# A change to a kernel

A Trainium2 kernel in raw Bass for eight cores. Each change is traced through the code before it is run; then its result is given, and at the end why.

## The inputs

From the reference program:

~~~python
D_MODEL = 1024
BATCH = 8
SEQ = 2048
DEPTH = 2
DEC_BATCH = 128
DEC_SEQ = 1
PAST_LEN = 16384
D_MIX = D_MODEL
D_A = 3 * D_MIX // 8
D_C = 3 * D_MIX // 8
D_B = D_MIX - D_A - D_C
POOL_WINDOWS = (2, 4, 8, 16)
N_POOL_GROUPS = len(POOL_WINDOWS)
POOL_GROUP_DIM = D_B // N_POOL_GROUPS
POOL_STATE = max(POOL_WINDOWS) - 1
CONV_A_WIDTH = 31
CONV_C_WIDTH = 3
D_IN = 2 * D_A + D_B + 3 * D_C
D_FF = 4 * D_MODEL
D_PLE = 256
EPS = 1e-6
def setup_inputs(seed: int = 0) -> dict:
    key = jax.random.key(seed)
    ks = jax.random.split(key, 32)
    f32 = jnp.float32
    nrm = lambda k, shape, s: jax.random.normal(k, shape, f32) * s
    return {
        "x_prompt": nrm(ks[0], (BATCH, SEQ, D_MODEL), 1.0),
        "x_sample": nrm(ks[1], (DEC_BATCH, DEC_SEQ, D_MODEL), 1.0),
        "state_conv_a": nrm(ks[2], (DEPTH, DEC_BATCH, CONV_A_WIDTH - 1, D_A), 1.0),
        "state_pool": nrm(ks[3], (DEPTH, DEC_BATCH, POOL_STATE, D_B), 1.0),
        "state_conv_c": nrm(ks[4], (DEPTH, DEC_BATCH, CONV_C_WIDTH - 1, D_C), 1.0),
        "p_prompt": nrm(ks[5], (DEPTH, BATCH, SEQ, D_PLE), 1.0),
        "p_sample": nrm(ks[6], (DEPTH, DEC_BATCH, DEC_SEQ, D_PLE), 1.0),
        "norm_mix_g": 1.0 + nrm(ks[7], (DEPTH, D_MODEL), 0.05),
        "w_in": nrm(ks[8], (DEPTH, D_MODEL, D_IN), D_MODEL ** -0.5),
        "conv_a_w": nrm(ks[9], (DEPTH, CONV_A_WIDTH, D_A), CONV_A_WIDTH ** -0.5),
        "conv_a_b": nrm(ks[10], (DEPTH, D_A), 0.02),
        "ln_a_g": 1.0 + nrm(ks[11], (DEPTH, D_A), 0.05),
        "ln_a_b": nrm(ks[12], (DEPTH, D_A), 0.02),
        "pool_w": nrm(ks[13], (DEPTH, N_POOL_GROUPS, POOL_GROUP_DIM, POOL_GROUP_DIM), POOL_GROUP_DIM ** -0.5),
        "pool_scale": 1.0 + nrm(ks[14], (DEPTH, D_B), 0.1),
        "conv_c_w": nrm(ks[15], (DEPTH, CONV_C_WIDTH, D_C), CONV_C_WIDTH ** -0.5),
        "w_out": nrm(ks[16], (DEPTH, D_MIX, D_MODEL), D_MIX ** -0.5),
        "norm_mlp_g": 1.0 + nrm(ks[17], (DEPTH, D_MODEL), 0.05),
        "w_up": nrm(ks[18], (DEPTH, D_MODEL, D_FF), D_MODEL ** -0.5),
        "w_down": nrm(ks[19], (DEPTH, D_FF, D_MODEL), D_FF ** -0.5),
        "norm_ple_g": 1.0 + nrm(ks[20], (DEPTH, D_MODEL), 0.05),
        "w_ple_gate": nrm(ks[21], (DEPTH, D_MODEL, D_MODEL), D_MODEL ** -0.5),
        "w_ple_proj": nrm(ks[22], (DEPTH, D_PLE, D_MODEL), D_PLE ** -0.5),
        "final_norm_g": 1.0 + nrm(ks[23], (D_MODEL,), 0.05),
    }
~~~

## The kernel

This version passes the check below. Parts that the changes do not touch are left out, as marked.

~~~python
import numpy as np
from contextlib import ExitStack
import concourse.bass as bass
import concourse.mybir as mybir
from concourse.bass_utils import run_bass_kernel_spmd
F32 = mybir.dt.float32
BF16 = mybir.dt.bfloat16
ALU = mybir.AluOpType
AF = mybir.ActivationFunctionType
AX = mybir.AxisListType
NCORES = 8
D = 1024
# ... lines 13 to 15 left out
SEGW = 1040
# ... lines 17 to 20 left out
DEPTH = 2
EPS = 1e-6
WIN = (2, 4, 8, 16)
NSLOT = 8
NSQ = 3
NQ, NDM = 24, 5
# ... lines 27 to 29 left out
P_CAB, P_LNG, P_LNB, P_PSC, P_CCW, P_QB, P_QG, P_QH, NPARAM = 56, 62, 68, 74, 78, 96, 144, 192, 240
class Tile:
    def __init__(self, idx, seg, li, s0, ph, ns=0):
        self.idx, self.li, self.s0, self.ph, self.ns = idx, li, s0, ph, ns
        self.lo, self.wp = s0 * 128, ph * 128
        self.w, self.h0 = self.wp + ns, seg * 1024 + s0 * 128
SEG_TILES = [
    [Tile(0, 0, 0, 0, 4), Tile(1, 0, 1, 4, 4)],
    [Tile(2, 1, 0, 0, 3), Tile(3, 1, 1, 3, 3), Tile(4, 1, 2, 6, 2, NS_TOK)],
]
PASSES = [(l, seg) for l in range(DEPTH) for seg in range(2)]
LAST = len(PASSES) - 1
def phase_order(ph, n, tiles, s_tail=0, r_head=0):
# ... lines 43 to 50 left out
def pass_steps(n):
    l, seg = PASSES[n]
    tiles = SEG_TILES[seg]
    main = phase_order("out", 8, tiles, r_head=OUT_HEAD)
    main += phase_order("up", 32, tiles, r_head=UP_HEAD)
    for ph, m, t in phase_order("down", 8, tiles, s_tail=1):
# ... lines 57 to 62 left out
    after = [[] for _ in range(len(main) + 1)]
    def later(i, lag):
        cols = lag * 512
# ... lines 66 to 72 left out
    for i, (ph, m, t) in enumerate(main):
        if ph in norm_of and (ph != "ple" or n == LAST):
# ... lines 75 to 90 left out
    nx = [(c, t) for t in norm_tiles(n) for c in range(8)]
# ... lines 92 to 97 left out
    after[ends] += [("norm", "nx", 0, t) for t in norm_tiles(n)]
# ... lines 99 to 106 left out
        out += extra
# ... lines 108 to 121 stand in the diff
    rows = [("np", "ple", c, t) for t in past for c in range(8)]
# ... lines 123 to 137 left out
    def inc(self, name, *key, by=1):
        self.now[name] = self.now.get(name, 0) + by
        self.made[(name,) + key] = self.now[name]
        return self.sem(name), by
    def dma(self, name, *key):
        return self.inc(name, *key, by=16)
# ... lines 144 to 148 left out
    def wait_ge(self, name, *key):
        v = self.marks.value((name,) + key)
        if self.past.get(name, 0) < v:
            self.eng.wait_ge(self.marks.sem(name), v)
            self.past[name] = v
def h_label(kind, n, c, t):
# ... lines 155 to 157 left out
        return "h", "down", n, c, t.idx
# ... lines 159 to 165 stand in the diff
        self.nc = bass.Bass("TRN2", target_bir_lowering=False)
        self.es = ExitStack()
        self.counted = counted
    def dram_in(self, name, shape):
        return self.nc.dram_tensor(name, list(shape), F32, kind="ExternalInput").ap()
    def dram_out(self, name, shape):
        return self.nc.dram_tensor(name, list(shape), F32, kind="ExternalOutput").ap()
    def sb(self, name, shape, dt):
        return self.es.enter_context(self.nc.sbuf_tensor(name, list(shape), dt))
    def declare(self):
        di, do = self.dram_in, self.dram_out
        self.xt = di("xt", [128, 8, TP])
        self.pt = di("pt", [DEPTH, 128, 2, TP])
        self.prm = di("prm", [128, NPARAM])
# ... lines 180 to 186 stand in the diff
            "w_in": di("w_in", [DEPTH, 17, 128, 1024]), "w_out": di("w_out", [DEPTH, 8, 128, 1024]),
# ... lines 188 to 200 left out
    def alloc(self):
        nc, sb = self.nc, self.sb
        self.M = Marks(nc, self.es, self.counted)
        self.H = sb("H", [128, 8, TP], F32)
        self.N = sb("N", [128, 8, SEGW], BF16)
        self.R = sb("R", [128, 32 * SEGW], BF16)
        self.HID = self.R[:, :].rearrange("p (c t) -> p c t", c=32)
        at = {"R": 0}
        def carve(home, shape, dt, lo=None):
            n = 1
            for s in shape:
                n *= s
            if lo is None:
                lo = at[home]
                at[home] = (lo + n * (4 if dt == F32 else 2) + 31) // 32 * 32
                assert at[home] <= 32 * SEGW * 2, (home, at[home])
            hi = lo + n * (4 if dt == F32 else 2)
            v = self.R[:, lo // 2:hi // 2]
            if dt == F32:
                v = v.bitcast(F32)
            if len(shape) == 2:
                v = v.rearrange("p (a b) -> p a b", a=shape[0])
# ... lines 223 to 235 stand in the diff
        self.V = carve("R", [10, 128], F32)
# ... lines 237 to 239 left out
        self.STU = carve("R", [2, 32], F32)
        self.STV = carve("R", [3, 18], F32)
        self.SCC = carve("R", [3, NS_TOK, 2], F32)
        self.FQ = [self.N[:, 4 + i // 2, (i % 2) * 512:(i % 2) * 512 + 512] for i in range(8)]
        self.PPL = self.N[:, 0:4, 0:512].rearrange("p i (k c) -> p i k c", k=4)
        self.WS = [sb("WS%d" % i, [128, 8, 128], BF16) for i in range(NSLOT)]
        self.DG = sb("DG", [128, NQ, NDM, 128], BF16)
# ... lines 247 to 250 left out
        self.WT = self.PT[:, :, :].rearrange("p c t -> p (c t)")[:, 0:NQ * NDM * 8 * 2].bitcast(F32)
# ... lines 252 to 256 left out
        self.PRM = sb("PRM", [128, NPARAM], F32)
        self.LNH = sb("LNH", [128, 12], F32)
        self.CST = sb("CST", [128, 8], F32)
        self.MSK = sb("MSK", [128, 16], F32)
        self.ONF = sb("ONF", [128, 128], F32)
        self.ONB = sb("ONB", [128, 128], BF16)
        self.BKF = sb("BKF", [128, 128], F32)
        self.BKB = sb("BKB", [128, 128], BF16)
        self.PW = sb("PW", [128, DEPTH, 2, 128], BF16)
        self.INVW = sb("INVW", [128, 2], F32)
        self.INVC = sb("INVC", [128, 2, 8, 2], F32)
        self.FIX = sb("FIX", [128, 8, 2], F32)
        self.RS = sb("RS", [128, SEGW], F32)
        self.ACC = self.RS[:, 0:512].rearrange("p (q m) -> p q m", q=4)
        self.SQ = [sb("SQ%d" % i, [128, 512], BF16) for i in range(NSQ)]
        stat = self.SQ[0][:, :].bitcast(F32)
        self.M2, self.RSTD = stat[:, 0:128], stat[:, 128:256]
        small = self.SQ[1][:, :].bitcast(F32)
        self.YAS = small[:, 0:48].rearrange("p (a b) -> p a b", a=3)
        self.TAS = small[:, 48:96].rearrange("p (a b) -> p a b", a=3)
# ... lines 277 to 283 stand in the diff
        self.bank_of = {}
# ... lines 285 to 291 stand in the diff
                i = len(of) % size
# ... lines 293 to 299 stand in the diff
                    sig(("glu", n, m, t.idx), ("glu", n, m, t.idx))
# ... lines 301 to 307 stand in the diff
                elif what == "gate":
# ... lines 309 to 319 left out
    def mix_order(self, n):
        seg = PASSES[n][1]
        tiles = SEG_TILES[seg]
# ... lines 323 to 325 left out
        if n == 0:
# ... lines 327 to 336 stand in the diff
        return self.UTW[n == 0][0:2]
# ... lines 338 to 354 left out
    def pe_program(self):
        nc, M = self.nc, self.M
        pe = Side(M, nc.tensor)
        holder, rest, slots, open_ = [None] * 8, list(range(8)), {}, {}
        def bank(key, freed_by, keep=False):
# ... lines 360 to 377 left out
        def project(key, freed_by, i, rhs, cols, order=range(8), k0=0):
# ... lines 379 to 385 left out
        def side_by_side(groups, rhs, cols, ks, part):
            for key, freed_by, i in groups if part != "last" else []:
                open_[key] = bank(key, freed_by)
            for at, k in enumerate(ks):
                moving = rhs(k)
                for key, freed_by, i in groups:
                    end = part != "first" and at == len(ks) - 1
                    ins = nc.tensor.matmul(open_[key][:, 0:cols], self.slot(i)[:, k, :], moving,
                                           start=(part != "last" and at == 0), stop=end)
                    if end:
                        ins.then_inc(*M.inc("mm", *key))
                        self.wdone[i] = key
        def sums(kind, n, c, t):
            at = self.sum_count.get((kind, n, t.idx), 0)
            self.sum_count[(kind, n, t.idx)] = at + 1
            if at == 0:
                if kind == "mlp":
                    freed_by = "lnv", kind, n, t.idx
                elif kind == "fin" or n == LAST and kind == "nx":
                    freed_by = "fo", kind, n, 7, t.idx
                else:
                    freed_by = "n", kind, n, 7, t.idx
                bank(("ss", kind, n, t.idx), freed_by, keep=True)
            pb = self.PB[self.bank_of[("ss", kind, n, t.idx)]]
            added = kind in POOLED and n >= 0
            if added:
                pe.wait_ge("pooled", kind, n, c, t.idx)
# ... lines 413 to 419 stand in the diff
        def give_back(kind, n, t):
            rest.append(self.bank_of[("ss", kind, n, t.idx)])
# ... lines 422 to 427 stand in the diff
            elif what in ("nm", "np") and m == 7:
                give_back(kind, n - 1, t)
            elif what == "a":
# ... lines 431 to 436 stand in the diff
            elif what == "u":
                us = [(("u", n, i, t.idx), ("us", n, i, t.idx), weight("w_in", n, 6 + i)) for i in range(2 if n == 0 else 0)]
# ... lines 439 to 454 stand in the diff
                for dm in range(NDM):
# ... lines 456 to 458 left out
        def ln_sums(n, g):
            if g == 0:
# ... lines 461 to 475 stand in the diff
                ins = nc.tensor.matmul(self.PB[self.bank_of[("ln_q", n)]][:, 0:128], self.BKB[:], self.YSQ[:, q, :],
# ... lines 477 to 490 left out
        def pool_map(n, tiles):
            for i in range(2):
                for t in tiles:
                    pb = bank(("pool", n, i, t.idx), ("mix_b", n, i, t.idx))
# ... lines 495 to 501 stand in the diff
                for t in SEG_TILES[PASSES[n][1]]:
                    gate(n, m, t, False)
        def mixing(n, seg):
            tiles = SEG_TILES[seg]
# ... lines 506 to 537 left out
        def out_rows(n, t):
            def rows(k):
                if k < 3:
                    pe.wait_ge("mix_a%d" % k, n)
                    if t.ns:
                        pe.wait_ge("mix_as", n, k)
                elif k < 5:
# ... lines 545 to 551 stand in the diff
            def groups(tile):
# ... lines 553 to 558 left out
                        side_by_side(groups(tile), out_rows(n, tile), tile.w, MIX_ORDER[:5], "first")
                side_by_side(groups(t), out_rows(n, t), t.w, MIX_ORDER[5:], "last")
            elif m == 0:
                side_by_side(groups(t), out_rows(n, t), t.w, MIX_ORDER, "all")
        def up(n, m, t):
            def rows(k):
                pe.wait_ge("np", n, k, t.idx)
                return self.N[:, k, t.lo:t.lo + t.w]
# ... lines 567 to 586 left out
            def rows(k):
                pe.wait_ge("n", "ple", n, k, t.idx)
                return self.NP[:, k, t.lo:t.lo + t.w]
# ... lines 590 to 633 left out
        for n, (l, seg) in enumerate(PASSES):
# ... lines 635 to 642 left out
    def act_program(self):
        nc, M = self.nc, self.M
        act = Side(M, nc.scalar)
        def psum(*key):
            act.wait_ge("mm", *key)
            return self.PB[self.bank_of[key]]
        def ring(bufs, of, key):
            i, held = of[key]
            if held is not None:
# ... lines 652 to 658 stand in the diff
            r = self.root(kind, n, t)
            act.wait_ge("sum", kind, n, self.sum_end[(kind, n, t.idx)], t.idx)
            pb = self.PB[self.bank_of[("ss", kind, n, t.idx)]]
            nc.scalar.activation(r, pb[:, 0:t.w], AF.Ln, bias=self.CST[:, 0:1]).then_inc(*M.inc("lnv", kind, n, t.idx))
            act.wait_ge("lnv", kind, n, t.idx)
            nc.scalar.activation(r, r, AF.Exp, scale=-1.0 if kind == "mlp" else -0.5).then_inc(*M.inc("rs", kind, n, t.idx))
        warmed = [0]
        def warm(func):
            if warmed[0]:
                act.wait_ge("warm", warmed[0])
            warmed[0] += 1
            nc.scalar.activation(self.CST[:, 4:5], self.CST[:, 1:2], func).then_inc(*M.inc("warm", warmed[0]))
        def u_copy(n, i, t):
            pb = psum("u", n, i, t.idx)
            ins = nc.scalar.copy(self.u_rows(n)[i][:, t.s0:t.s0 + t.ph, 2:130], pb[:, 0:t.wp].rearrange("p (s m) -> p s m", s=t.ph))
# ... lines 674 to 688 stand in the diff
            for q in range(j * 8, j * 8 + 8):
                ins = nc.scalar.activation(self.YQ[:, q, :], self.YQ[:, q, :], AF.Identity, bias=self.col(P_QH + l * 24 + q),
                                           scale=self.col(P_QG + l * 24 + q))
# ... lines 692 to 695 left out
            nc.scalar.activation(self.T[:], self.YQ[:, j * 8:j * 8 + 8, :], AF.Tanh).then_inc(*M.inc("th", n, j))
# ... lines 697 to 708 left out
        def mixing(n, l, seg):
            for what, j, t in self.mix_order(n):
# ... lines 711 to 714 left out
                elif what == "c":
                    cc = ring(self.SIG, self.sig_of, ("cc", n, j, t.idx))
                    nc.scalar.copy(cc[:, 0:t.w], psum("cc", n, j, t.idx)[:, 0:t.w]).then_inc(*M.inc("cc", n, j, t.idx))
                elif what == "gate":
# ... lines 719 to 724 stand in the diff
                    silu_samples(n, l)
# ... lines 726 to 732 stand in the diff
                square(kind, n, m, t)
            elif what == "norm":
                inverse(kind, n, t)
            elif what == "out":
                act.wait_ge("h", "out", n, m, t.idx)
                nc.scalar.activation(self.N[:, m, t.lo:t.lo + t.w], self.H[:, m, t.h0:t.h0 + t.w], AF.Copy,
                                     scale=self.gain("mlp", n, m)).then_inc(*M.inc("np", n, m, t.idx))
            elif what == "up":
# ... lines 741 to 743 left out
                pb = self.PB[self.bank_of[("up", n, m, t.idx)]]
# ... lines 745 to 761 stand in the diff
                    s = ring(self.SIG, self.sig_of, ("glu", n, m, t.idx))
                    nc.scalar.activation(s[:, 0:t.w], pb[:, 0:t.w], AF.Tanh, scale=0.5).then_inc(*M.inc("sg", n, m, t.idx))
                elif what == "u":
# ... lines 765 to 770 stand in the diff
    def dve_program(self):
        nc, M = self.nc, self.M
        dve = Side(M, nc.vector)
        def psum(*key):
            dve.wait_ge("mm", *key)
            return self.PB[self.bank_of[key]]
# ... lines 777 to 785 left out
        def normed(kind, n, c, t):
            buf = self.N if kind == "nx" else self.NP
            if kind == "nx":
                dve.wait_ge(*h_label(kind, n, c, t))
# ... lines 790 to 805 stand in the diff
            dve.wait_ge("sg", n, j, t.idx)
            av = psum("av", n, j, t.idx)
            if PASSES[n][1] == 1:
                nc.vector.scalar_tensor_tensor(
                    self.STA[:, j, t.s0 * 4:(t.s0 + t.ph) * 4].rearrange("p (s m) -> p s m", s=t.ph),
                    s[:, 0:t.wp].rearrange("p (s m) -> p s m", s=t.ph)[:, :, 124:128], 1.0,
                    av[:, 0:t.wp].rearrange("p (s m) -> p s m", s=t.ph)[:, :, 124:128], op0=ALU.add, op1=ALU.mult)
# ... lines 813 to 820 stand in the diff
            chained(nc.vector.scalar_tensor_tensor(self.YAS[:, j, :], self.STA[:, j, 32:48], self.CAWT[:, j, 30:31],
# ... lines 822 to 862 left out
        def samples_centred(n):
            dve.wait_ge("m2_s", n)
            mean = psum("ln_ss", n)[:, 0:16]
            nc.vector.scalar_tensor_tensor(self.LNS[:, 1, :], psum("ln_qs", n)[:, 0:16], float(D) / DA, self.LNS[:, 0, :],
                                           op0=ALU.mult, op1=ALU.subtract).then_inc(*M.inc("var_s", n))
# ... lines 868 to 873 left out
                                    ).then_inc(*M.inc("xn_s", n))
# ... lines 875 to 894 stand in the diff
                chained(ins)
                chained(nc.vector.tensor_tensor(self.FIX[:], sums[:, :, 2:4], self.INVC[:, i, :, :], op=ALU.mult))
                ins = nc.vector.tensor_tensor(out[:, :, 0:2], self.FIX[:], u[:, :, 2:4], op=ALU.subtract)
            ins.then_inc(*M.inc("pld", n, i))
# ... lines 899 to 906 left out
        def conv_c(n, l, seg, j):
# ... lines 908 to 920 left out
            if seg == 1:
# ... lines 922 to 925 left out
                ins = nc.vector.scalar_tensor_tensor(a, v0, w0, a, op0=ALU.mult, op1=ALU.add)
# ... lines 927 to 933 stand in the diff
            g = self.SIG[self.sig_of[("ple", n, m, t.idx)][0]][:, 0:t.w]
# ... lines 935 to 939 left out
            nc.vector.scalar_tensor_tensor(h, g, 0.5, h, op0=ALU.mult, op1=ALU.add).then_inc(*M.inc("h", "ple", n, m, t.idx))
# ... lines 941 to 944 left out
        def mixing(n, l, seg):
# ... lines 946 to 954 stand in the diff
                if n > 0 and g < len(SEG_TILES[1 - seg]):
# ... lines 956 to 963 stand in the diff
# ... lines 964 to 974 left out
# ... lines 975 to 980 stand in the diff
            for t in tiles[1:]:
# ... lines 982 to 1035 left out
        nc.vector.tensor_scalar(self.PRM[:, P_QG:NPARAM], self.PRM[:, P_QG:NPARAM], 0.5, None, op0=ALU.mult).then_inc(*M.inc("halves"))
        past(0, 0)
        for n, (l, seg) in enumerate(PASSES):
            if n > 0:
                past(n, seg)
            for what, kind, m, t in A_STEPS[n]:
# ... lines 1042 to 1054 left out
                if n == 0 and what == "nm" and m == 7 and t is SEG_TILES[0][0]:
                    dve.wait_ge("blk_in")
                    chained(nc.vector.tensor_scalar(self.MSK[:], self.MSK[:], 0.5, None, op0=ALU.mult))
                    nc.vector.tensor_scalar(self.BKB[:], self.BKF[:], 1.0 / D, None, op0=ALU.mult)
# ... lines 1059 to 1066 stand in the diff
    def pool_program(self):
        nc, M = self.nc, self.M
        pool = Side(M, nc.gpsimd)
        count = [0]
        def load(i):
            name, n, at = self.worder[i]
            if i >= NSLOT:
                pool.wait_ge("mm", *self.wdone[i - NSLOT])
            k = 4 if name == "w_pp" else 8
            nc.gpsimd.dma_start(out=self.WS[i % NSLOT][:, 0:k, :],
                                in_=self.wd[name][PASSES[n][0], at].rearrange("p (k n) -> p k n", k=k)
                                ).then_inc(*M.dma("w%d" % (i % NSLOT), i))
# ... lines 1079 to 1115 left out
            nc.gpsimd.tensor_copy(t4[0:64, :, 2:130], t2[0:64, :, 2:130]).then_inc(*M.inc("tw", n, i))
        def add_conv(n):
            pool.wait_ge("yq", n, 1)
            chained(nc.gpsimd.tensor_tensor(self.ACC, self.YQ[:, 0:4, :], self.YQ[:, 4:8, :], op=ALU.add))
            for g in (2, 3):
                pool.wait_ge("yq", n, g)
                chained(nc.gpsimd.tensor_tensor(self.ACC, self.ACC, self.YQ[:, g * 4:g * 4 + 4, :], op=ALU.add))
            pool.wait_ge("yq", n, 4)
            nc.gpsimd.tensor_tensor(self.ACC, self.ACC, self.YQ[:, 16:20, :], op=ALU.add).then_inc(*M.inc("ln_acc", n))
# ... lines 1125 to 1139 left out
        for n in range(LAST + 1):
            behind = 0
            for what, kind, m, t in STEPS[n]:
                if what in ("out", "up"):
# ... lines 1144 to 1156 stand in the diff
        begin = [self.worder.index(("w_in", n, 6)) for n in range(LAST + 1)]
        for i in range(NSLOT, len(self.worder)):
            name, n, at = self.worder[i]
            if name == "w_down" and at == 24:
                load_p(n)
            if name == "w_down" and at == 8 and n == LAST:
                pool.wait_ge("mm", "up", n, 31, SEG_TILES[PASSES[n][1]][-1].idx)
                for k in range(4):
                    nc.gpsimd.dma_start(out=self.PPL[:, k, :, :], in_=self.wd["w_pp"][PASSES[n][0], k].rearrange("p (k n) -> p k n", k=4)
# ... lines 1166 to 1171 stand in the diff
                if i == self.worder.index(("w_in", conv, 11)) + NSLOT:
# ... lines 1173 to 1176 left out
    def sp_program(self):
# ... lines 1178 to 1193 stand in the diff
            sp.wait_ge("ym", n, j)
# ... lines 1195 to 1201 stand in the diff
            nc.sync.dma_start(out=self.npp[l], in_=self.STU[:, :, 0:16]).then_inc(*M.dma("so_out", n, 2))
            nc.sync.dma_start(out=self.npn[l], in_=self.STU[:, :, 16:32]).then_inc(*M.dma("so_out", n, 3))
            sp.wait_ge("stv", n, 2)
# ... lines 1205 to 1215 stand in the diff
            if seg == 1:
                sp.wait_ge("mm", "down", n - 1, 7, SEG_TILES[0][-1].idx)
                nc.sync.dma_start(out=self.SCC[:], in_=self.scct[l]).then_inc(*M.dma("st_in", n))
# ... lines 1219 to 1226 stand in the diff
                nc.sync.dma_start(out=self.nap[l], in_=self.STA[:, :, 0:32]).then_inc(*M.dma("so_out", n, 0))
                nc.sync.dma_start(out=self.nan[l], in_=self.STA[:, :, 32:48]).then_inc(*M.dma("so_out", n, 1))
            for j in range(3):
                shuffle_back(n, j)
            if n == 0:
                sp.wait_ge("mm", "cb", 0, 2, SEG_TILES[0][-1].idx)
# ... lines 1233 to 1302 left out
    prm = np.concatenate([chunks(norm_mix_g, 8), chunks(norm_mlp_g, 8), chunks(norm_ple_g, 8), chunks(f(final_norm_g)[None], 8),
                          chunks(conv_a_b, 3), chunks(ln_a_g, 3), chunks(ln_a_b, 3), chunks(pool_scale, 2),
                          chunks(f(conv_c_w).reshape(DEPTH * 3, DC), 3), blocks(conv_a_b), blocks(ln_a_g), blocks(ln_a_b)], axis=1)
# ... lines 1306 to 1342 left out
    def rows(a):
        a = np.asarray(a).transpose(0, 3, 2, 1)
        return a.reshape(DEPTH, a.shape[1], -1)
# ... lines 1346 to 1358 left out
~~~

## The check

Each version is built for the chip and then run in the instruction-level simulator with its race detector on. The run must end, and the outputs must be finite and agree with the reference within bounds. A version can fail by a data race, a semaphore race, a deadlock, NaN or inf, wrong values, a read of memory that it has not written, or a refusal by the build. The simulator fills memory that was never written with NaN and refuses most reads of bytes that still belong to an earlier tile.

## Change 1, to the kernel above

~~~diff
--- before.py
+++ after.py
@@ -108,14 +108,16 @@
     return out, after[-1]
 def first_steps():
     t_a, t_b = SEG_TILES[0]
-    def squares(t):
-        return [("sq", "nx", c, t) for c in range(8)]
+    def sq(t, *cs):
+        return [("sq", "nx", c, t) for c in cs]
+    def sums(t, *cs):
+        return [("sum", "nx", c, t) for c in cs]
     def rest(t):
-        return [("sum", "nx", c, t) for c in range(8)] + [("norm", "nx", 0, t)] + [("nm", "nx", c, t) for c in range(8)]
-    out = [s for c in range(8) for s in (("sq", "nx", c, t_a), ("sum", "nx", c, t_a))] + rest(t_a)[8:]
-    out += [("u", "", i, t_a) for i in range(2)] + [("a", "", 0, t_a)] + squares(t_b)[:NSQ] + [("a", "", j, t_a) for j in (1, 2)]
-    out += [s for c in range(8) for s in ([("sq", "nx", c, t_b)] if c >= NSQ else []) + [("sum", "nx", c, t_b)]] + rest(t_b)[8:]
-    return out + [("u", "", i, t_b) for i in range(2)] + [("a", "", j, t_b) for j in range(3)]
+        return [("norm", "nx", 0, t)] + [("nm", "nx", c, t) for c in range(8)]
+    out = [s for c in range(8) for s in sq(t_a, c) + sums(t_a, c)] + rest(t_a)
+    out += [("u", "", i, t_a) for i in range(2)] + [("a", "", 0, t_a)] + sq(t_b, 0, 1) + [("a", "", 1, t_a)] + sq(t_b, 2, 3, 4)
+    out += [("a", "", 2, t_a)] + sq(t_b, 5, 6, 7) + sums(t_b, *range(8)) + rest(t_b)
+    return out + [("a", "", j, t_b) for j in range(3)] + [("u", "", i, t_b) for i in range(2)]
 def later_steps(n):
     tiles, past = SEG_TILES[PASSES[n][1]], SEG_TILES[PASSES[n - 1][1]]
     out = [("u", "", 0, t) for t in tiles] + TAIL[n - 1] + [("u", "", 1, t) for t in tiles]
@@ -159,7 +161,7 @@
     if kind == "fin":
         return "h", "ple", n, c, t.idx
     if n + 1 <= 1:
-        return ("x_in%d" % c, t.idx) if t.idx == 0 else ("x_in_t%d" % t.idx,)
+        return ("x_in%d" % c, t.idx) if t.idx < 2 else ("x_in_t%d" % t.idx,)
     return "h", "ple", n - 1, c, t.idx
 class Builder:
     def __init__(self, counted):
@@ -180,7 +182,7 @@
         self.caw = di("caw", [128, DEPTH, 3, 31])
         self.wt = di("wt", [DEPTH, 128, NQ * NDM * 8])
         self.blk = di("blk", [128, 128]); self.msk = di("msk", [128, 16])
-        self.gd = self.nc.dram_tensor("gd", [LAST + 1, 3, 128 * 1024], BF16).ap()
+        self.gd = self.nc.dram_tensor("gd", [LAST + 1, 3, 128 * 8 * 132], BF16).ap()
         self.yd = self.nc.dram_tensor("yd", [LAST + 1, 3, 128 * 1024], BF16).ap()
         self.pw = di("pw", [128, DEPTH, 2, 128])
         self.wd = {
@@ -223,13 +225,14 @@
             if len(shape) == 3:
                 v = v.rearrange("p (a b c) -> p a b c", a=shape[0], b=shape[1])
             return v
-        self.MIX = carve("R", [8, SEGW], BF16)
+        self.GLU = carve("R", [3, 8, 132], BF16)
+        early = at["R"] = self.mix_at(8) * 2
         self.NP = carve("R", [8, SEGW], BF16)
         sums = at["R"]
-        early = 8 * SEGW * 2
         self.UTW = {first: [carve("R", [8, 130], F32, lo=(early if first else sums) + i * 4160) for i in range(4)]
                     for first in (True, False)}
         self.YQ = carve("R", [NQ, 128], F32)
+        self.XQ = [carve("R", [512], BF16, lo=sums + i * 1024) for i in range(12)]
         self.YM = carve("R", [NQ, 128], BF16, lo=at["R"])
         self.YSQ = carve("R", [NQ, 128], BF16)
         self.GQ = carve("R", [NQ, 4 + 128], BF16, lo=at["R"])
@@ -277,7 +280,7 @@
         self.LNS = small[:, 128:160].rearrange("p (a b) -> p a b", a=2)
         self.SMT = small[:, 160:192].rearrange("p (a b) -> p a b", a=2)
         self.YSS = self.SQ[1][:, 384:432].rearrange("p (a b) -> p a b", a=3)
-        self.GC = sb("GC", [128, NQ, 4], BF16)
+        self.GC = sb("GC", [128, 3, 8, 4], BF16)
         self.VC = sb("VC", [128, 3, 2], F32)
         self.UC = sb("UC", [128, 2, 8, 2], F32)
         self.PB = [self.es.enter_context(nc.psum_tensor("pb%d" % i, [128, 512], F32)) for i in range(8)]
@@ -285,7 +288,7 @@
         self.worder, self.wdone = [], {}
         self.rings()
     def rings(self):
-        self.sig_of, self.sq_of, self.fin_of = {}, {}, {}
+        self.sig_of, self.sq_of, self.fin_of, self.first_of = {}, {}, {}, {}
         def ring(of, size):
             held = [None] * size
             def put(key, freed_by):
@@ -293,7 +296,7 @@
                 of[key] = (i, held[i])
                 held[i] = freed_by
             return put
-        sig, sq, fin = ring(self.sig_of, 2), ring(self.sq_of, NSQ), ring(self.fin_of, 8)
+        sig, sq, fin, first = ring(self.sig_of, 2), ring(self.sq_of, NSQ), ring(self.fin_of, 8), ring(self.first_of, 12)
         for n, (l, seg) in enumerate(PASSES):
             for what, kind, m, t in A_STEPS[n]:
                 if what == "a":
@@ -301,7 +304,7 @@
                 elif what == "gate":
                     sig(("ple", n - 1, m, t.idx), ("h", "ple", n - 1, m, t.idx))
                 elif what == "sq":
-                    sq((kind, n - 1, m, t.idx), ("sum", kind, n - 1, m, t.idx))
+                    first((kind, n - 1, m, t.idx), ("sum", kind, n - 1, m, t.idx))
             for what, j, t in self.mix_order(n):
                 if what == "c":
                     sig(("cc", n, j, t.idx), ("v", n, j, t.idx))
@@ -327,10 +330,15 @@
             out[4:4] = [("c", 0, t) for t in tiles]
             out += [("ln", 0, None), ("silu", 0, None)]
         else:
-            out += [("c", 0, tiles[0]), ("ln", 0, None)] + [("c", 0, t) for t in tiles[1:]] + [("silu", 0, None)]
+            out += [("c", 0, tiles[0]), ("ln", 0, None)] + [("c", 0, t) for t in tiles[1:]]
+            out += ([("ln_s", 0, None)] if seg else []) + [("silu", 0, None)]
         out += [("c", 1, tiles[0]), ("silu", 1, None)] + [("c", 1, t) for t in tiles[1:]] + [("silu", 2, None)]
         out += [("silu_s", 0, None)] if seg else []
         return out + [("c", 2, t) for t in tiles] + [("pool", 0, None)] + gates(2, 3, 4, 5)
+    def mix_at(self, k):
+        return k * SEGW if k < 3 else 3 * 8 * 132 + (k - 3) * SEGW
+    def mix(self, k):
+        return self.R[:, self.mix_at(k):self.mix_at(k) + SEGW]
     def slot(self, i):
         return self.WS[i % NSLOT] if i >= 0 else self.WX[-1 - i]
     def u_rows(self, n):
@@ -413,7 +421,10 @@
             else:
                 pe.wait_ge("sq", kind, n, c, t.idx)
             key = (kind, n, c, t.idx)
-            q = self.FQ[self.fin_of[key][0]] if kind == "fin" else self.SQ[self.sq_of[key][0]]
+            if n < 0:
+                q = self.XQ[self.first_of[key][0]]
+            else:
+                q = self.FQ[self.fin_of[key][0]] if kind == "fin" else self.SQ[self.sq_of[key][0]]
             nc.tensor.matmul(pb[:, 0:t.w], self.ONB[:], q[:, 0:t.w],
                              start=(at == 0), stop=(at == 7 or added)).then_inc(*M.inc("sum", kind, n, c, t.idx))
             self.sum_end[(kind, n, t.idx)] = c
@@ -422,6 +433,11 @@
         def mix_rows(n, t):
             pe.wait_ge("n", "nx", n - 1, 7, t.idx)
             return lambda k: self.N[:, k, t.lo:t.lo + t.w]
+        def fresh_rows(t):
+            def rows(k):
+                pe.wait_ge("n", "nx", -1, k, t.idx)
+                return self.N[:, k, t.lo:t.lo + t.w]
+            return rows
         def a_step(n, what, kind, m, t):
             if what == "sum":
                 sums(kind, n - 1, m, t)
@@ -431,6 +447,9 @@
                 sg, sv = weight("w_in", n, 3 + m), weight("w_in", n, m)
                 ag = ("ag", n, m, t.idx), ("sg", n, m, t.idx), sg
                 av = ("av", n, m, t.idx), ("glu", n, m, t.idx), sv
+                if n == 0 and m == 0 and t is SEG_TILES[0][1]:
+                    side_by_side([ag, av], fresh_rows(t), t.w, range(8), "all")
+                    return
                 rhs = mix_rows(n, t)
                 project(*ag, rhs, t.w)
                 project(*av, rhs, t.w)
@@ -439,16 +458,12 @@
                 if n > 0:
                     project(("u", n, m, t.idx), ("us", n, m, t.idx), weight("w_in", n, 6 + m), mix_rows(n, t), t.w)
                 elif m == 0:
-                    def rows(k):
-                        pe.wait_ge("n", "nx", n - 1, k, t.idx)
-                        return self.N[:, k, t.lo:t.lo + t.w]
-                    side_by_side(us, rows, t.w, range(8), "all")
+                    side_by_side(us, fresh_rows(t), t.w, range(8), "all")
             elif what == "gate":
                 gate(n - 1, m, t, False)
         def conv(n, g):
             pb = bank(("conv", n, g), ("yq", n, g))
             pe.wait_ge("diag", PASSES[n][0], g // 2)
-            pe.wait_ge("glu_past", n)
             pe.wait_ge("gq%d" % (g // 2), n)
             for a in range(4):
                 q = g * 4 + a
@@ -461,15 +476,11 @@
                 bank(("ln_s", n), ("xm", n, 2), keep=True)
                 bank(("ln_q", n), ("var", n), keep=True)
             pe.wait_ge("ysq", n, g)
-            if n > 0 and g == 5:
+            if g == 5:
                 pe.wait_ge("ln_acc", n)
-            rows = [self.YQ[:, q, :] for q in range(g * 4, g * 4 + 4)]
-            if n > 0:
-                rows = [self.ACC[:, a, :] for a in range(4)] + rows if g == 5 else []
-            for a, row in enumerate(rows):
-                ins = nc.tensor.matmul(self.PB[self.bank_of[("ln_s", n)]][:, 0:128], self.BKF[:], row,
-                                       start=(a == 0 and (n > 0 or g == 0)), stop=(g == 5 and a == len(rows) - 1))
-            if g == 5:
+                for a in range(8):
+                    row = self.ACC[:, a, :] if a < 4 else self.YQ[:, 16 + a, :]
+                    ins = nc.tensor.matmul(self.PB[self.bank_of[("ln_s", n)]][:, 0:128], self.BKF[:], row, start=(a == 0), stop=(a == 7))
                 ins.then_inc(*M.inc("mm", "ln_s", n))
             for a in range(4):
                 q = g * 4 + a
@@ -495,7 +506,7 @@
                     pe.wait_ge("pld", n, i)
                     if t.ns:
                         pe.wait_ge("pls", n, i)
-                    nc.tensor.matmul(pb[:, 0:t.w], self.PW[:, PASSES[n][0], i, :], self.MIX[:, 3 + i, t.lo:t.lo + t.w],
+                    nc.tensor.matmul(pb[:, 0:t.w], self.PW[:, PASSES[n][0], i, :], self.mix(3 + i)[:, t.lo:t.lo + t.w],
                                      start=True, stop=True).then_inc(*M.inc("mm", "pool", n, i, t.idx))
         def gates(n, *ms):
             for m in ms if n >= 0 else []:
@@ -545,7 +556,7 @@
                     pe.wait_ge("mix_b", n, k - 3, t.idx)
                 else:
                     pe.wait_ge("mix_c", n, k - 5, t.idx)
-                return self.MIX[:, k, t.lo:t.lo + t.w]
+                return self.mix(k)[:, t.lo:t.lo + t.w]
             return rows
         def out(n, m, t):
             tiles = SEG_TILES[PASSES[n][1]]
@@ -652,7 +663,10 @@
                 act.wait_ge(*held)
             return bufs[i]
         def square(kind, n, c, t):
-            q = ring(*((self.FQ, self.fin_of) if kind == "fin" else (self.SQ, self.sq_of)), (kind, n, c, t.idx))
+            if n < 0:
+                q = ring(self.XQ, self.first_of, (kind, n, c, t.idx))
+            else:
+                q = ring(*((self.FQ, self.fin_of) if kind == "fin" else (self.SQ, self.sq_of)), (kind, n, c, t.idx))
             act.wait_ge(*h_label(kind, n, c, t))
             nc.scalar.activation(q[:, 0:t.w], self.H[:, c, t.h0:t.h0 + t.w], AF.Square).then_inc(*M.inc("sq", kind, n, c, t.idx))
         def inverse(kind, n, t):
@@ -674,15 +688,21 @@
             if t.ns:
                 ins = nc.scalar.copy(self.STU[:, i, 16:32], pb[:, t.wp:t.w])
             ins.then_inc(*M.inc("us", n, i, t.idx))
+        def ln_root(n, sfx, rstd):
+            act.wait_ge("var" + sfx, n)
+            nc.scalar.activation(rstd, rstd, AF.Ln, bias=self.CST[:, 0:1]).then_inc(*M.inc("lnvar" + sfx, n))
+            act.wait_ge("lnvar" + sfx, n)
+            nc.scalar.activation(rstd, rstd, AF.Exp, scale=-0.5).then_inc(*M.inc("rstd" + sfx, n))
         def ln(n, seg):
             warm(AF.Ln)
-            for sfx, bank, m2, rstd, cols in (("", "ln_s", self.M2, self.RSTD, 128),
-                                              ("_s", "ln_ss", self.LNS[:, 0, :], self.LNS[:, 1, :], 16))[:1 + seg]:
-                nc.scalar.activation(m2, psum(bank, n)[:, 0:cols], AF.Square).then_inc(*M.inc("m2" + sfx, n))
-                act.wait_ge("var" + sfx, n)
-                nc.scalar.activation(rstd, rstd, AF.Ln, bias=self.CST[:, 0:1]).then_inc(*M.inc("lnvar" + sfx, n))
-                act.wait_ge("lnvar" + sfx, n)
-                nc.scalar.activation(rstd, rstd, AF.Exp, scale=-0.5).then_inc(*M.inc("rstd" + sfx, n))
+            nc.scalar.activation(self.M2, psum("ln_s", n)[:, 0:128], AF.Square).then_inc(*M.inc("m2", n))
+            ln_root(n, "", self.RSTD)
+            if seg == 1:
+                nc.scalar.activation(self.LNS[:, 0, :], psum("ln_ss", n)[:, 0:16], AF.Square).then_inc(*M.inc("m2_s", n))
+            else:
+                warm(AF.Tanh)
+        def ln_samples(n):
+            ln_root(n, "_s", self.LNS[:, 1, :])
             warm(AF.Tanh)
         def silu(n, l, j):
             act.wait_ge("xn", n, j)
@@ -719,6 +739,8 @@
                     ple_tanh(n - 1, j, t)
                 elif what == "ln":
                     ln(n, seg)
+                elif what == "ln_s":
+                    ln_samples(n)
                 elif what == "silu":
                     silu(n, l, j)
                 elif what == "silu_s":
@@ -726,7 +748,7 @@
                 elif what == "pool":
                     for i in range(2):
                         for tt in SEG_TILES[seg]:
-                            nc.scalar.activation(self.MIX[:, 3 + i, tt.lo:tt.lo + tt.w], psum("pool", n, i, tt.idx)[:, 0:tt.w],
+                            nc.scalar.activation(self.mix(3 + i)[:, tt.lo:tt.lo + tt.w], psum("pool", n, i, tt.idx)[:, 0:tt.w],
                                                  AF.Copy, scale=self.col(P_PSC + l * 2 + i)).then_inc(*M.inc("mix_b", n, i, tt.idx))
         def step(n, what, kind, m, t):
             if what == "sq":
@@ -745,17 +767,21 @@
                 nc.scalar.activation(self.HID[:, m, t.lo:t.lo + t.w], pb[:, 0:t.w], AF.Square).then_inc(*M.inc("hid", n, m, t.idx))
             elif what in ("ple", "gate"):
                 ple_tanh(n if what == "ple" else n - 1, m, t)
-        act.wait_ge("prm_in")
+        t = SEG_TILES[0][0]
+        for c in range(1, 8, 2):
+            nc.scalar.dma_start(out=self.H[:, c, t.h0:t.h0 + t.w], in_=self.xt[:, c, t.h0:t.h0 + t.w]).then_inc(*M.dma("x_in%d" % c, 0))
+        nc.scalar.dma_start(out=self.PRM[:], in_=self.prm).then_inc(*M.dma("prm_in"))
         act.wait_ge("consts")
         nc.scalar.activation(self.CST[:, 2:3], self.CST[:, 1:2], AF.Ln).then_inc(*M.inc("table"))
-        act.wait_ge("halves")
         for n, (l, seg) in enumerate(PASSES):
             for what, kind, m, t in A_STEPS[n]:
                 if what == "sq":
                     square(kind, n - 1, m, t)
                 elif what == "norm":
+                    if n == 0 and t.li:
+                        warm(AF.Ln)
                     inverse(kind, n - 1, t)
-                    if n > 0 and t is SEG_TILES[PASSES[n - 1][1]][-1]:
+                    if n == 0 or t is SEG_TILES[PASSES[n - 1][1]][-1]:
                         warm(AF.Tanh)
                 elif what == "a":
                     pb = psum("ag", n, m, t.idx)
@@ -765,6 +791,8 @@
                     u_copy(n, m, t)
                 elif what == "gate":
                     ple_tanh(n - 1, m, t)
+            if n == 0:
+                act.wait_ge("halves")
             mixing(n, l, seg)
             for s in STEPS[n] + (TAIL[n] if n == LAST else []):
                 step(n, *s)
@@ -790,16 +818,18 @@
             scaled(kind, n, c, t, buf[:, c, t.lo:t.lo + t.w]).then_inc(*M.inc("n", kind, n, c, t.idx))
         def final(kind, n, c, t):
             scaled(kind, n, c, t, self.H[:, c, t.h0:t.h0 + t.w]).then_inc(*M.inc("fo", kind, n, c, t.idx))
-        def build_diag(l, j):
-            nc.vector.tensor_tensor(self.DG[:, j * 8:j * 8 + 8, :, :].rearrange("p q d (r c) -> p (q d r) c", c=16),
-                                    self.MSK[:].unsqueeze(1).broadcast_to([128, 320, 16]),
-                                    self.WT[:, j * 320:j * 320 + 320].unsqueeze(2).broadcast_to([128, 320, 16]), op=ALU.mult
-                                    ).then_inc(*M.inc("diag", l, j))
+        def build_diag(l, j, half=None):
+            q, nq = (j * 8, 8) if half is None else (j * 8 + 4 * half, 4)
+            ins = nc.vector.tensor_tensor(self.DG[:, q:q + nq, :, :].rearrange("p q d (r c) -> p (q d r) c", c=16),
+                                          self.MSK[:].unsqueeze(1).broadcast_to([128, nq * 40, 16]),
+                                          self.WT[:, q * 40:(q + nq) * 40].unsqueeze(2).broadcast_to([128, nq * 40, 16]), op=ALU.mult)
+            if half != 0:
+                ins.then_inc(*M.inc("diag", l, j))
         def past(n, seg):
             if seg == 0:
-                ins = nc.vector.memset(self.GQ[:, :, 0:4], 0.0)
+                ins = nc.vector.memset(self.GLU[:, :, :, 0:4], 0.0)
             else:
-                ins = nc.vector.tensor_copy(self.GQ[:, :, 0:4], self.GC[:])
+                ins = nc.vector.tensor_copy(self.GLU[:, :, :, 0:4], self.GC[:])
             ins.then_inc(*M.inc("glu_past", n))
         def glu(n, j, t):
             s = self.SIG[self.sig_of[("glu", n, j, t.idx)][0]]
@@ -813,8 +843,9 @@
             if t.ns:
                 nc.vector.scalar_tensor_tensor(self.STA[:, j, 32:48], s[:, t.wp:t.w], 1.0, av[:, t.wp:t.w],
                                                op0=ALU.add, op1=ALU.mult)
-            nc.vector.scalar_tensor_tensor(self.MIX[:, j, t.lo:t.lo + t.wp], s[:, 0:t.wp], 1.0, av[:, 0:t.wp],
-                                           op0=ALU.add, op1=ALU.mult).then_inc(*M.inc("glu", n, j, t.idx))
+            nc.vector.scalar_tensor_tensor(self.GLU[:, j, t.s0:t.s0 + t.ph, 4:132], s[:, 0:t.wp].rearrange("p (s m) -> p s m", s=t.ph), 1.0,
+                                           av[:, 0:t.wp].rearrange("p (s m) -> p s m", s=t.ph), op0=ALU.add, op1=ALU.mult
+                                           ).then_inc(*M.inc("glu", n, j, t.idx))
         def states(n, l, j):
             dve.wait_ge("glu", n, j, SEG_TILES[1][-1].idx)
             chained(nc.vector.tensor_scalar(self.STA[:, j, :], self.STA[:, j, :], 0.5, None, op0=ALU.mult))
@@ -875,20 +906,20 @@
         def samples_gated(n):
             for j in range(3):
                 dve.wait_ge("th_s", n, j)
-                nc.vector.scalar_tensor_tensor(self.MIX[:, j, 1024:1040], self.TAS[:, j, :], 1.0, self.YAS[:, j, :],
+                nc.vector.scalar_tensor_tensor(self.mix(j)[:, 1024:1040], self.TAS[:, j, :], 1.0, self.YAS[:, j, :],
                                                op0=ALU.add, op1=ALU.mult).then_inc(*M.inc("mix_as", n, j))
         def pool_samples(n):
             for i in range(2):
                 dve.wait_ge("us", n, i, SEG_TILES[1][-1].idx)
                 chained(nc.vector.tensor_tensor(self.SMT[:, 0, :], self.SSS[:, i, :], self.STU[:, i, 16:32], op=ALU.add))
-                nc.vector.scalar_tensor_tensor(self.MIX[:, 3 + i, 1024:1040], self.SMT[:, 0, :], self.INVW[:, i:i + 1], self.STU[:, i, 16:32],
+                nc.vector.scalar_tensor_tensor(self.mix(3 + i)[:, 1024:1040], self.SMT[:, 0, :], self.INVW[:, i:i + 1], self.STU[:, i, 16:32],
                                                op0=ALU.mult, op1=ALU.subtract).then_inc(*M.inc("pls", n, i))
                 dve.wait_ge("pls", n, i)
         def window_means(n, seg, i):
             u = self.u_rows(n)[i]
             dve.wait_ge("tw", n, i)
             sums = self.window_rows(n)[1]
-            out = self.MIX[:, 3 + i, 0:1024].rearrange("p (s m) -> p s m", s=8)
+            out = self.mix(3 + i)[:, 0:1024].rearrange("p (s m) -> p s m", s=8)
             ins = nc.vector.scalar_tensor_tensor(out, sums[:, :, 2:130], self.INVW[:, i:i + 1], u[:, :, 2:130],
                                                  op0=ALU.mult, op1=ALU.subtract)
             if seg == 0:
@@ -927,7 +958,7 @@
             chained(ins)
             for t in SEG_TILES[seg]:
                 cb = psum("cb", n, j, t.idx)
-                nc.vector.tensor_tensor(self.MIX[:, 5 + j, t.lo:t.lo + t.w], cb[:, 0:t.w], self.RS[:, t.lo:t.lo + t.w], op=ALU.mult
+                nc.vector.tensor_tensor(self.mix(5 + j)[:, t.lo:t.lo + t.w], cb[:, 0:t.w], self.RS[:, t.lo:t.lo + t.w], op=ALU.mult
                                         ).then_inc(*M.inc("mix_c", n, j, t.idx))
             dve.wait_ge("mix_c", n, j, SEG_TILES[seg][-1].idx)
         def gated_ple(n, m, t):
@@ -946,9 +977,8 @@
             tiles = SEG_TILES[seg]
             for g in range(6):
                 if g == 4 and seg == 0:
-                    for j in range(3):
-                        dve.wait_ge("gq%d" % j, n)
-                    nc.vector.tensor_copy(self.GC[:], self.GQ[:, :, 128:132]).then_inc(*M.inc("gc", n))
+                    dve.wait_ge("glu", n, 2, tiles[-1].idx)
+                    nc.vector.tensor_copy(self.GC[:], self.GLU[:, :, :, 128:132]).then_inc(*M.inc("gc", n))
                 if g == 0 and n > 0:
                     dve.wait_ge("pld", n, 0)
                 conv_out(n, l, g)
@@ -956,8 +986,8 @@
                     gated_ple(n - 1, 1, SEG_TILES[1 - seg][g])
                 if seg == 1 and g == 4:
                     states(n, l, 2)
-                if n == 0 and g in (1, 3):
-                    window_means(n, seg, 1 if g == 1 else 0)
+                if n == 0 and g == 3:
+                    window_means(n, seg, 1)
             if seg == 0:
                 dve.wait_ge("gc", n)
             gated_x(n, 0, tiles[0])
@@ -975,6 +1005,8 @@
             if seg == 1:
                 pool_samples(n)
             conv_c(n, l, seg, 0)
+            if n == 0:
+                window_means(n, seg, 0)
             gated_a(n, 0)
             gated_x(n, 1, tiles[0])
             gated_a(n, 1)
@@ -1059,8 +1091,12 @@
                     chained(nc.vector.tensor_scalar(self.BKF[:], self.BKF[:], 1.0 / DA, None, op0=ALU.mult))
                     nc.vector.tensor_copy(self.CST[:, 3:4], self.CST[:, 1:2]).then_inc(*M.inc("blocks"))
                     dve.wait_ge("wt_in", 0)
-                    for j in range(3):
-                        build_diag(0, j)
+                    build_diag(0, 0)
+                if n == 0 and what == "a" and (m, t.li) in ((0, 0), (0, 1), (1, 1)):
+                    if t.li == 0:
+                        build_diag(0, 1)
+                    else:
+                        build_diag(0, 2, m)
             mixing(n, l, seg)
             for s in STEPS[n] + (TAIL[n] if n == LAST else []):
                 step(n, *s)
@@ -1144,13 +1180,10 @@
                     behind = max(behind, self.worder.index(("w_" + what, n, m)) + NSLOT)
                 elif what == "sq" and kind in POOLED:
                     added.setdefault(behind, []).append((kind, n, m, t))
-        load(0)
-        load(1)
-        pool.wait_ge("x_in7", 0)
-        for i in range(2, NSLOT):
+        pool.wait_ge("x_in0", 0)
+        for i in range(NSLOT):
             load(i)
         nc.gpsimd.dma_start(out=self.PW[:], in_=self.pw).then_inc(*M.dma("pw_in"))
-        pool.wait_ge("x_in_t1")
         for at in (11, 14, 8, 12, 15, 9, 13, 16, 10):
             nc.gpsimd.dma_start(out=self.WX[at - 8], in_=self.wd["w_in"][0, at].rearrange("p (k n) -> p k n", k=8)
                                 ).then_inc(*M.dma("wx%d" % (at - 8)))
@@ -1166,6 +1199,8 @@
                                         ).then_inc(*M.dma("last_pp"))
             if i - 10 in begin:
                 windows(begin.index(i - 10), 1)
+                if i - 10 == begin[0]:
+                    add_conv(0)
             if i - 14 in begin:
                 windows(begin.index(i - 14), 0)
             for conv in range(1, LAST + 1):
@@ -1178,16 +1213,17 @@
         nc, M = self.nc, self.M
         sp = Side(M, nc.sync)
         def load_x(t):
-            for c in range(8):
+            for c in range(0, 8, 1 if t.idx else 2):
                 nc.sync.dma_start(out=self.H[:, c, t.h0:t.h0 + t.w], in_=self.xt[:, c, t.h0:t.h0 + t.w]
-                                  ).then_inc(*(M.dma("x_in%d" % c, t.idx) if t.idx == 0 else M.dma("x_in_t%d" % t.idx)))
+                                  ).then_inc(*(M.dma("x_in%d" % c, t.idx) if t.idx < 2 else M.dma("x_in_t%d" % t.idx)))
         def shuffle_out(n, j):
+            sp.wait_ge("glu_past", n)
             sp.wait_ge("glu", n, j, SEG_TILES[PASSES[n][1]][-1].idx)
             nc.sync.dma_start(out=self.gd[n, j].rearrange("(s p m) -> p s m", s=8, p=128),
-                              in_=self.MIX[:, j, 0:1024].rearrange("p (s m) -> p s m", s=8)).then_inc(*M.dma("gd%d" % j, n))
+                              in_=self.GLU[:, j, :, :]).then_inc(*M.dma("gd%d" % j, n))
         def shuffle_in(n, j):
             sp.wait_ge("gd%d" % j, n)
-            nc.sync.dma_start(out=self.GQ[:, j * 8:j * 8 + 8, 4:132], in_=self.gd[n, j].rearrange("(p q m) -> p q m", p=128, q=8)
+            nc.sync.dma_start(out=self.GQ[:, j * 8:j * 8 + 8, :], in_=self.gd[n, j].rearrange("(p q m) -> p q m", p=128, q=8)
                               ).then_inc(*M.dma("gq%d" % j, n))
         def shuffle_back(n, j):
             yd = self.yd[n, j]
@@ -1195,7 +1231,7 @@
             nc.sync.dma_start(out=yd.rearrange("(p q m) -> p q m", p=128, q=8), in_=self.YM[:, j * 8:j * 8 + 8, :]
                               ).then_inc(*M.dma("yd", n, j))
             sp.wait_ge("yd", n, j)
-            nc.sync.dma_start(out=self.MIX[:, j, 0:1024].rearrange("p (s m) -> p s m", s=8),
+            nc.sync.dma_start(out=self.mix(j)[:, 0:1024].rearrange("p (s m) -> p s m", s=8),
                               in_=yd.rearrange("(s p m) -> p s m", s=8, p=128)).then_inc(*M.dma("mix_a%d" % j, n))
         def new_states(n, l):
             sp.wait_ge("stu", n, 1)
@@ -1205,11 +1241,9 @@
             sp.wait_ge("v", n, 2, SEG_TILES[1][-1].idx)
             nc.sync.dma_start(out=self.ncp[l], in_=self.STV[:, :, 0:2]).then_inc(*M.dma("so_out", n, 4))
             nc.sync.dma_start(out=self.ncn[l], in_=self.STV[:, :, 2:18]).then_inc(*M.dma("so_out", n))
-        nc.sync.dma_start(out=self.PRM[:], in_=self.prm).then_inc(*M.dma("prm_in"))
+        load_x(SEG_TILES[0][0])
         nc.sync.dma_start(out=self.BKF[:], in_=self.blk).then_inc(*M.dma("blk_in"))
         nc.sync.dma_start(out=self.MSK[:], in_=self.msk).then_inc(*M.dma("blk_in"))
-        load_x(SEG_TILES[0][0])
-        sp.wait_ge("x_in7", 0)
         nc.sync.dma_start(out=self.WT, in_=self.wt[0]).then_inc(*M.dma("wt_in", 0))
         load_x(SEG_TILES[0][1])
         for n, (l, seg) in enumerate(PASSES):
@@ -1219,8 +1253,8 @@
             shuffle_out(n, 0)
             shuffle_out(n, 1)
             shuffle_in(n, 0)
+            shuffle_in(n, 1)
             shuffle_out(n, 2)
-            shuffle_in(n, 1)
             shuffle_in(n, 2)
             if seg == 1:
                 sp.wait_ge("ya_s", n, 2)
~~~

### Trace

1. The diff in order.
 - `first_steps`: reorders squares, sums, `a` and `u` for tiles 0 and 1.
 - `h_label`: for `t.idx < 2` the label becomes `("x_in%d" % c, t.idx)`; tile 1 formerly used `x_in_t1`.
 - `gd`: 128 * 8 * 132 elements per (n, j).
 - `alloc`: `MIX` is replaced by `GLU` [3, 8, 132] and `mix(k)`; `XQ` is twelve 1024-byte squares at `sums`; `GC` is [3, 8, 4].
 - `rings`: `first_of` with 12 slots; squares of `A_STEPS` go there.
 - `mix_order`: `ln_s` added. `sums`, `a_step`, `conv`, `ln_sums`: `XQ`, `fresh_rows`, no `glu_past` wait, `ACC` for every n.
 - ACT: `ln_root`, `ln_samples`, odd chunks of tile 0 and `PRM` loaded on the ACT queue, `halves` awaited later.
 - DVE: split `build_diag`, `past` and `glu` on `GLU`, `window_means(0, ., 0)` moved later.
 - Pool: waits for `x_in0` only, adds `add_conv(0)`. SP: `load_x` split by parity, `x_in7` wait removed, shuffles carry 132 columns.

2. The layout in R. `GLU` has 3 * 8 * 132 = 3168 elements. `mix_at(8)` = 3168 + 5 * 1040 = 8368, so `early` = 16736 bytes, a multiple of 32. NP ends at 33376 = `sums`, and YQ ends at 45664. `XQ[11]` ends at 33376 + 12288 = 45664, exactly YQ's end. GQ follows YSQ at 51808. The growth against the old 16640 start is 96 bytes.

3. Does `mix(j)` destroy a `GLU` row still in use? `mix(1)` is elements 1040 to 2080 and touches both `GLU[0]` and `GLU[1]`. SP waits for `gd0`, `gd1` and `gd2` in its three `shuffle_in` calls before any `shuffle_back`. The DVE copy of `GLU[:, :, :, 128:132]` is awaited by `dve.wait_ge("gc", n)` before `gated_x`, ahead of the gated output that makes `ym`. That closes it.

4. Do the shuffled shapes keep the convolution's past? The write flattens as (s, p, m), the read as (p, q, m), each 8 * 128 * 132 = 135168 elements. Row s * 128 + p maps to p' * 8 + q, with the same 132 columns, so columns 0:4 travel with their row. `GC` takes columns 128:132, the last four of each row. SP waits for `glu_past` before `shuffle_out`, and PE waits for the `gq` DMA; the removed PE wait is covered.

5. Can YQ overwrite `XQ` while PE reads a square? YQ is written by `conv_out`, behind the convolution's bank result. PE issues the first sums earlier, and the Trainium skill's TensorE page says matmuls start and complete in program order. The ACT writer of `XQ` precedes the sum through `sq`. Closed for n = 0.

6. Are squares in `A_STEPS[n]` for n > 0 still given a ring slot? `rings` now puts all of them in `first_of`, while `square` reads `sq_of` when its n is not negative. This would matter only if `TAIL` held an `sq`; the lines of `pass_steps` that decide it are left out. Nothing is concluded.

7. Can Pool block on `add_conv(0)`? The first weights are 6, 7, 3, 0, 4, 1, 5, 2 in slots 0 to 7, and `begin[0]` is 0. At i = 10, `windows(0, 1)` runs first, then `add_conv(0)` waits up to `yq` 4. DVE at g == 3 needs `tw(0, 1)`, already produced. `windows(0, 0)` at i = 14 serves the moved `window_means(n, seg, 0)`, after all six conv groups. No cycle on these lines; PE's mixing order is left out.

8. The input loads. Tile 0 now comes from two queues. SP runs `for c in range(0, 8, 1 if t.idx else 2)`, giving c = 0, 2, 4, 6. ACT runs `for c in range(1, 8, 2)` with `.then_inc(*M.dma("x_in%d" % c, 0))`, giving 1, 3, 5, 7. Tile 1 comes wholly from SP: c = 0 to 7, with `M.dma("x_in%d" % c, t.idx) if t.idx < 2`. Each semaphore `x_in0` to `x_in7` therefore receives two increments of 16, one per tile.

9. What orders the two increments of, say, `x_in1`? The tile-0 DMA is issued by ACT, the tile-1 DMA by SP. SP's new sequence is `load_x(SEG_TILES[0][0])`, BKF, MSK, WT, `load_x(SEG_TILES[0][1])`, with no wait among them. The old `sp.wait_ge("x_in7", 0)` stood there and is removed; moreover tile 1 then counted on `x_in_t1`. Pool's waits do not gate SP. ACT's first wait comes after its DMA starts and does not gate SP either. The two DMAs are unordered.

10. What value do the waits use? `inc` adds 16 to `now` and records it as the mark. One of the two loads gets 16 and the other 32; which depends on the program construction order, left out. Where tile 0's load gets the 16, a wait for 16 exists: ACT's `act.wait_ge(*h_label(kind, n, c, t))` before `AF.Square`, and DVE's in `normed`. That wait can be met by the other tile's 16, or by a mixture of partial completions from both. The Trainium skill's DMA page warns of just this: two DMAs in flight sharing a semaphore may satisfy a wait before the intended one has landed.

11. Do even chunks close by being on one queue? `x_in0` has tile 0 and tile 1 both from SP. The same DMA page states that completion is not FIFO per issuing engine, so this does not order them. Pool's `pool.wait_ge("x_in0", 0)` is exposed as well. Is the sharing harmless because a consumer waits for the total, as with `blk_in`? No: the tiles have separate keys, and the lower mark is awaited while both may be in flight.

12. Remaining places. `PRM` moves to ACT, and the dropped `prm_in` wait there leaves ACT with `consts` before its first table warm-up and `halves` before mixing. `build_diag` halves cover q = 16 to 19 and 20 to 23, and the second increments `diag`. On the seg 1 side `ln_samples` now follows the remaining `cc` copies; the DVE lines around it are left out, so no cycle is shown.

13. Weighing. The layout and shuffle changes close by step 3's `gd` waits and step 4's arithmetic. The shared `x_in` semaphores do not close: two unordered DMA increments can meet one wait, on every schedule at the very start, before any mixing. The read of H that may follow is a consequence of that. The forecast is a semaphore race on `x_in%d`.

Verdict before the run: it fails with a semaphore race (chance of passing: 8 in 100).

### Result

The version failed with a semaphore race.

~~~text
SemaphoreRace: SP (I-16535) increments semaphore 166:s_x_in0 from 16 to 32 and is not ordered after Pool (I-15203)'s wait for it >= 16, which can be met by SP (I-16528) (incremented it to 16) and also by this update: on hardware the wait may pass after either.
~~~

## Trying a fix

Steps 8 to 11 found it: tiles 0 and 1 share `x_in0` to `x_in7`. SP (I-16528) raises `s_x_in0` to 16 and SP (I-16535) to 32, with nothing between, so Pool (I-15203)'s wait for 16 may count either. A repair can order every tile-1 increment after the tile-0 one.

~~~diff
--- before.py
+++ after.py
@@ -1215,4 +1215,6 @@
         def load_x(t):
             for c in range(0, 8, 1 if t.idx else 2):
+                if t.idx == 1:
+                    sp.wait_ge("x_in%d" % c, 0)
                 nc.sync.dma_start(out=self.H[:, c, t.h0:t.h0 + t.w], in_=self.xt[:, c, t.h0:t.h0 + t.w]
                                   ).then_inc(*(M.dma("x_in%d" % c, t.idx) if t.idx < 2 else M.dma("x_in_t%d" % t.idx)))
~~~

SP now issues each tile-1 chunk only after the tile-0 increment of the same semaphore, whether SP or ACT issued that load. The waits for 16 are then safe, and no semaphore is added. The odd chunks need ACT's loads counted before SP's; the order of the methods makes that likely, and otherwise SP would wait for 32 and deadlock. A later fault in the moved `GLU`, `XQ` or window steps may still be hidden. Chance of passing: 72 in 100.

The patched version failed with a data race.

~~~text
RaceCondition: Serialization hazard (Pool instruction with Q7 core 0 reading SBUF partitions 64-79 then Pool instruction with Q7 core 4 reading SBUF partitions 64-79): the earlier instruction is Pool instruction #34 and engine Pool is only synchronized with Pool instructions through #33 when the current instruction issues; two Q7 cores both reading, or both writing, the same 16 SBUF partitions at the same time can corrupt data and hang the Pool engine (seen on trn2 hardware). Make the Pool engine wait for the earlier instruction's completion before it issues the current one.
Earlier instruction:
I-15240 :  PL TensorTensor out=[dt.float32@R_set+1072266:[[16640, 64], [130, 8], [1, 128]]] in=[dt.float32@R_set+1071226:[[16640, 64], [130, 8], [1, 128]], dt.float32@R_set+1071225:[[16640, 64], [130, 8], [1, 128]]] op=AluOpType.add 
Current instruction:
[cut]
~~~

### A second try, on top of the first

The first fault no longer shows; one that it hid does. I-15240 is Pool #34, an add on 64 partitions from partition 64, so its core 0 reads 64-79. The current instruction is cut; likely it is the first add of `add_conv(0)`, placed by the change behind `windows(0, 1)`, whose core 4 reads 64-79. Only the closing copy of `windows` raises `tw`, and Pool does not wait for it. `add_conv` waits for `yq`, 1. In later passes DVE waits for `pld`, n, 0 before its first `conv_out`, which puts `tw` behind `yq`; pass 0 has no such wait, and its first `window_means` comes at `g == 3`. The repair has Pool wait for `tw`, 0, 1 before the adds. Their last add is followed likewise by `windows(0, 0)`, so `ln_acc` is awaited too.

~~~diff
--- before.py
+++ after.py
@@ -1201,5 +1201,7 @@
                 windows(begin.index(i - 10), 1)
                 if i - 10 == begin[0]:
+                    pool.wait_ge("tw", 0, 1)
                     add_conv(0)
+                    pool.wait_ge("ln_acc", 0)
             if i - 14 in begin:
                 windows(begin.index(i - 14), 0)
~~~

The copy that raises `tw` is issued after #34, and all eight cores must signal before it completes, so its count covers #34. Both new waits are for counts that Pool's own earlier instructions raise; neither needs another engine to pass it, so no cycle is added. They use existing semaphores. Still open are left-out lines of `windows`, PE's order around the moved window means, and values after the new layout. Chance of passing: 77 in 100.

The patched version passed the check.

The pass confirms both repairs in the simulator; the patched version was not run on a chip. The waits in `load_x` and on `tw` put real order where both messages found none. SP gives up overlap: each tile-1 chunk waits for its tile-0 chunk; one semaphore per tile and chunk would avoid that. The `ln_acc` wait was not tested alone, rests on left-out lines of `windows` and may be unneeded. "with nothing between" is loose: six DMAs stand there, but no wait.

## Why change 1 failed

Two rules decide the runs. The first: when two DMAs raise one semaphore, the increment that a `>=` wait did not count must be ordered after the wait or after the increments that it counted. By the Trainium skill's DMA page, issue order on one queue supplies neither. Before the change tile 1 counted on `x_in_t1`, and `sp.wait_ge("x_in7", 0)` also held its loads back. Pool's own wait on these labels only paces weight loads, but ACT and DVE wait on them before reading `self.H`, so a chip could read stale input; not run.

The second rule is in the next message: a Q7 core does not wait for another core's share of the preceding Pool instruction, and cores are counted from the operand's start partition. An instruction that starts at partition 64 therefore gives core 0 the partitions that core 4 takes in a full-width add. Pool must wait in between. Before the change pass 0 had no `add_conv`, and `ln_sums` read the `YQ` rows directly, so these two never met. On a chip the overlap can corrupt data or hang the Pool engine.

The trace in hindsight. The forecast of a semaphore race was right. Steps 8, 9 and 11 decided it, step 11 naming the very wait in the message.

Step 10 is false in "which depends on the program construction order" for `x_in0`: SP builds both, so tile 0 has 16 and tile 1 has 32, as the message shows. For odd chunks the construction order is unprinted; the patched version's pass bears out that ACT's loads count first, since otherwise SP would wait for a count that its own later load supplies.

Step 7's "No cycle on these lines" stands, but it checked only blocking. It missed that the added `add_conv(0)` follows `windows(0, 1)` on Pool with no wait on `tw`. The second run failed with a data race. Its current instruction is cut from the message, so that it is an add of `add_conv(0)` is inferred from the printed order; the pass with waits added only around that call bears it out. So the change brought in two faults, and the trace found one. Step 6 and step 12 left doubts over left-out lines; the patched version, with those lines unchanged, settles them for the check.

To carry over. When a change moves a second DMA onto a semaphore whose lower count is awaited, check that its increments are ordered after every such wait or after the increments that the wait counts, especially if the same change deletes a wait between the two loads. When it puts one Pool instruction behind another, check start partitions and waits as well as cycles.
